# A change to a kernel

A Trainium2 kernel in raw Bass. Each change is traced through the code before it is run; then its result is given, and at the end why.

## The inputs

From the reference program:

~~~python
D_MODEL = 1024
BATCH = 1
SEQ = 256
DEPTH = 1
DEC_BATCH = 1
DEC_SEQ = 2048
PAST_LEN = 128
ATT_HEADS = 8
KV_HEADS = 2
HEAD_DIM = 64
GQA_GROUP = ATT_HEADS // KV_HEADS
ATT_W = ATT_HEADS * HEAD_DIM
WINDOW = 128
BLOCK = 128
N_BUCKETS = 32
MAX_DIST = 128
HY_CH = D_MODEL - ATT_W
SHORT_K = 3
FILTER_HIDDEN = 64
N_BANDS = 16
POS_DIM = 1 + 2 * N_BANDS
FAST_DECAY_PCT = 0.3
SLOW_DECAY_PCT = 1.5
DECAY_TARGET = 1e-2
IN_W = 3 * HY_CH + (ATT_HEADS + 2 * KV_HEADS) * HEAD_DIM
D_FF = -(-8 * D_MODEL // (3 * 256)) * 256
EPS = 1e-6
kernel_name = "hymba_style_hyena_window_gqa_encoder"
_drawn_inputs = setup_inputs
def setup_inputs(seed: int = 0) -> dict:
    key = jax.random.key(seed)
    ks = jax.random.split(key, 24)
    nrm = lambda k, shape, s: jax.random.normal(k, shape, jnp.float32) * s
    return {
        "x_prompt": nrm(ks[0], (BATCH, SEQ, D_MODEL), 1.0),
        "x_sample": nrm(ks[1], (DEC_BATCH, DEC_SEQ, D_MODEL), 1.0),
        "norm1": 1.0 + nrm(ks[2], (DEPTH, D_MODEL), 0.02),
        "w_in": nrm(ks[3], (DEPTH, D_MODEL, IN_W), D_MODEL ** -0.5),
        "conv_w": nrm(ks[4], (DEPTH, SHORT_K, 3 * HY_CH), SHORT_K ** -0.5),
        "conv_b": nrm(ks[5], (DEPTH, 3 * HY_CH), 0.02),
        "f_w1": nrm(ks[6], (DEPTH, POS_DIM, FILTER_HIDDEN), POS_DIM ** -0.5),
        "f_b1": nrm(ks[7], (DEPTH, FILTER_HIDDEN), 0.02),
        "f_freq": 1.0 + nrm(ks[8], (DEPTH, FILTER_HIDDEN), 0.02),
        "f_w2": nrm(ks[9], (DEPTH, FILTER_HIDDEN, FILTER_HIDDEN), FILTER_HIDDEN ** -0.5),
        "f_b2": nrm(ks[10], (DEPTH, FILTER_HIDDEN), 0.02),
        "f_w3": nrm(ks[11], (DEPTH, FILTER_HIDDEN, 2 * HY_CH), FILTER_HIDDEN ** -0.5),
        "hy_skip": nrm(ks[12], (DEPTH, HY_CH), 1.0),
        "q_gain": 1.0 + nrm(ks[13], (DEPTH, HEAD_DIM), 0.02),
        "k_gain": 1.0 + nrm(ks[14], (DEPTH, HEAD_DIM), 0.02),
        "sink": nrm(ks[15], (DEPTH, ATT_HEADS), 0.5),
        "rel_bias": nrm(ks[16], (N_BUCKETS, ATT_HEADS), 0.5),
        "hy_gain": 1.0 + nrm(ks[17], (DEPTH, HY_CH), 0.02),
        "at_gain": 1.0 + nrm(ks[18], (DEPTH, ATT_W), 0.02),
        "w_out": nrm(ks[19], (DEPTH, D_MODEL, D_MODEL), D_MODEL ** -0.5),
        "norm2": 1.0 + nrm(ks[20], (DEPTH, D_MODEL), 0.02),
        "w_gate_up": nrm(ks[21], (DEPTH, D_MODEL, 2 * D_FF), D_MODEL ** -0.5),
        "w_down": nrm(ks[22], (DEPTH, D_FF, D_MODEL), D_FF ** -0.5),
    }
def setup_inputs(seed=0):
    import zlib
    import numpy as np
    out = dict(_drawn_inputs(seed))
    spreads = {}
    factors = {'conv_b': 3.008,
     'f_b1': 3.137,
     'f_freq': 5.406,
     'f_b2': 2.736,
     'q_gain': 5.386,
     'k_gain': 5.625,
     'sink': 8.0,
     'hy_gain': 5.013,
     'at_gain': 5.449,
     'norm2': 5.226}
    for name, (base, spread) in spreads.items():
        noise = np.random.default_rng([zlib.crc32(name.encode()), seed]).standard_normal(out[name].shape)
        drawn = base * np.exp(spread * noise) if base else spread * noise
        out[name] = __import__('jax').numpy.asarray(drawn.astype(out[name].dtype))
    for name, factor in factors.items():
        out[name] = (out[name] * factor).astype(out[name].dtype)
    return out
~~~

## The kernel

This version passes the check below. Parts that the changes do not touch are left out, as marked.

~~~python
import math
from contextlib import ExitStack
import concourse.bass as bass
from concourse import mybir
P = 128
D = 1024
KT = D // P
LS, LP = 2048, 256
T = LS + LP
NTT = T // P
CH = 384
NCH = T // CH
# ... lines 13 to 27 left out
SB0 = 16512
# ... lines 29 to 76 left out
def woven(main, side):
    for _ in main:
        next(side, None)
    for _ in side:
        pass
class Place:
    def __init__(self, nc, tag, base):
        self.nc, self.tag, self.end = nc, tag, base
    def sb(self, name, shape, dt=F32):
        size = 4 * math.prod(shape[1:]) if dt != BF16 else 2 * math.prod(shape[1:])
        held = self.nc.alloc_sbuf_tensor_at(f"{self.tag}_{name}", shape, dt, offset=self.end)
        self.end += (size + 31) // 32 * 32
        return held
def front(nc, ctx, early, x, w_in, norm1, conv, gains, block_ones, ident_in, z, f_w1, f_w2, f_w3, f_cols, skip, decay, fwd, inv, p_fwd, p_inv, dft16,
# ... lines 91 to 97 stand in the diff
        return 8 if r < NG else 10
    def first_unit(r):
        return 8 * r if r <= NG else 8 * NG + 10 * (r - NG)
    def event(r, i, c):
        return 2 * (first_unit(r) + i) + c
# ... lines 103 to 107 left out
        return event(r, i, c) if r < NG else 2 * NU + 2 * CT * (r - NG) + 2 * x0_tile(i) + c
    def other_number(r, i, c):
        return 12 * (r - NG) + 2 * (i - 2) + c
# ... lines 111 to 117 stand in the diff
        return [(0, P, 0), (P, CH, 1)] if split_chunk(r, c) else [(0, CH, 0)]
    def x0_stores(r, k, c):
# ... lines 120 to 126 stand in the diff
        return 7 * r - (r >= NG) + j
    def last_turn(n):
        return turn_number(n // GT, n % GT)
    def unit_of(e):
        for r in range(ROUNDS):
            if e < 2 * first_unit(r + 1):
                return r, e // 2 - first_unit(r), e % 2
# ... lines 134 to 138 left out
        rd, i, c = unit_of(e)
# ... lines 140 to 147 left out
    def columns(n):
# ... lines 149 to 152 left out
        if i < 2 or i >= 8:
            return [(x0_tile(i) * P, P, 0)]
        if i < 6:
# ... lines 156 to 162 stand in the diff
                norm_rows(n)
        norm(0)
        norm(1)
        weights(0)
        turn(0, 0)
        norm(2)
        turn(0, 1)
# ... lines 170 to 176 stand in the diff
            else:
                norm(GT - 2)
            turn(r, 3)
            norm(GT * r + GT - 1)
            if r:
                yield
            for i in range(units_of(r)):
                n = first_unit(r) + i
                if n + 1 < UN:
                    weights(n + 1)
                now[0] = event(r, i, 0)
                u_turn(now[0])
                first_half(r, i, 0)
# ... lines 190 to 194 left out
                if i == 0:
                    turn(r, 5)
                second_half(r, i, 0)
                evict(r, i, 0)
                if i == 0 and peeks(r):
                    turn(r, 6)
                if 1 <= i <= 4 and r < ROUNDS - 1:
                    norm(GT * r + GT + i)
                if i == end and r < ROUNDS - 1:
                    turn(r + 1, 0)
                yield
                now[0] = event(r, i, 1)
                u_turn(now[0])
                first_half(r, i, 1)
# ... lines 209 to 214 stand in the diff
                if i < end or r == ROUNDS - 1:
                    evict(r, i, 1)
                    yield
    def nothing(*_):
        pass
    r = Room(nc, ctx, "pr")
    pr = Place(nc, "pr", SB0)
    xhi = pr.sb("xhi", [P, KT, WD], F32R)
    xlo = pr.sb("xlo", [P, KT, WD], F32R)
    raw = pr.sb("raw", [P, 2, KT, P])
    whi = pr.sb("whi", [P, 2, KT, P], F32R)
    wlo = pr.sb("wlo", [P, 2, KT, P], F32R)
    xs = pr.sb("xs", [P, 5, D])
# ... lines 228 to 236 left out
    cx_at = pr.end
# ... lines 238 to 299 left out
    rows_at = ir.end
    rows = ir.sb("rows", [P, 2, HY])
    bias = ir.sb("bias", [P, HEADS, CH])
    bias_end = ir.end
    kept_on = Place(nc, "am", qp.end)
# ... lines 305 to 312 left out
    kvst = [Place(nc, "pr", at).sb(name, [P, 2, CH], F32R) for name, at in (("kvst_a", ust_at), ("kvst_b", gbc_at))]
    held = Room(nc, early, "pr")
    acc = held.ps("acc", [P, 2, 512])
    turned = held.ps("turned", [P, 2, 512])
    gen = held.ps("gen", [P, 4, 512])
    gbc_in, ident_here, consts = r.sem("gbc_in"), r.sem("ident_here"), r.sem("consts")
    set_up, warm, gain_ready, edge_high, edge_low = r.sem("set_up"), r.sem("warm"), r.sem("gain_ready"), r.sem("edge_high"), r.sem("edge_low")
    x_in = r.sems("x_in", 5)
    summed, rooted, inverted, scaled = (r.sem(n) for n in ("summed", "rooted", "inverted", "scaled"))
    x_turned, x_high, x_low = r.sem("x_turned"), r.sem("x_high"), r.sem("x_low")
    x_copied, x_saved = r.sem("x_copied"), r.dma_sem("x_saved")
    raw_in, w_high, w_low = r.sems("raw_in", 2), r.sem("w_high"), r.sem("w_low")
    unit_done, hyena_out, other_out = r.sem("unit_done"), r.sem("hyena_out"), r.sem("other_out")
# ... lines 326 to 355 left out
    free_again = f.own + [*us_in, u_high, u_low, u_spectral, uo_re, uo_im, *ha_in, *hk_in, ha_high, ha_low, h_spectral, y_summed, y_high,
                          gbc_in, consts, gain_ready, warm, set_up, ident_here, summed, rooted, inverted, scaled, x_turned]
    def turned_rows(rd, j, h):
# ... lines 359 to 364 stand in the diff
        return w % 2 == 1 and w < 2 * N2
    def thirds(tile64):
        return tile64.rearrange("p (a c) -> p a c", a=3)
    def half_of(tile64, half):
        return tile64[:, HT * half:HT * half + HT]
    def side(now, wave, wave_mid, wave_end, made_step, weigh_step, prompt, first_eighth, eighth,
             first_u, u_step, product_step, return_step, first_z, z_step, eighth_parts, z_parts, opening):
        while now[0] < 2:
# ... lines 373 to 444 left out
    def sync(sp, opening):
        def bring_x(n):
            if 5 <= n < NTT + 5:
                sp.wait_ge(x_saved, 16 * (n - 4))
            if n >= 5:
                sp.wait_ge(x_low, 2 * last_turn(n - 5) + 2)
            sp.dma_start(xs[:, n % 5, :], x[n * P:(n + 1) * P, :] if n < NTT else xkeep_dram[n - NTT]).then_inc(x_in[n % 5], 16)
        def save_x(rd, j):
            n = GT * rd + j
            if n < NTT:
                if n:
                    sp.wait_ge(x_saved, 16 * n)
                sp.wait_ge(x_copied, 2 * n + 2)
                sp.dma_start(xkeep_dram[n], xs[:, n % 5, :]).then_inc(x_saved, 16)
# ... lines 459 to 468 left out
        def turn(rd, j):
            if 1 <= j < GT:
                save_x(rd, j - 1)
            if 2 <= j < GT:
                refill(rd, j - 2)
# ... lines 474 to 477 left out
        def weights(n):
# ... lines 479 to 486 left out
        def store(rd, i, c):
# ... lines 488 to 494 left out
            elif i < 6:
                m = query_number(rd, i, c)
                sp.wait_ge(normed, m + 1)
                sp.dma_start(qk_dram[i - 2, :, to:to + CH], oc[:, m % 2, :]).then_inc(q_out[m % 2], 16)
            elif i == 6:
                sp.wait_ge(k_low, 2 * g + c + 1)
                sp.dma_start(k2_dram[:, :, to:to + CH].rearrange("b p c -> p b c"), kvst[c][:].bitcast(F32)).then_inc(kv_stored[c], 16)
        def store_rows(m):
            tok, k = (GT * (m // 8) + 3 * (m % 2)) * P, m % 8 // 2
            sp.wait_ge(u_copied, m + 1)
            sp.dma_start(u_rows[tok:tok + CH, k * P:(k + 1) * P].rearrange("(j p) c -> p j c", p=P), ust[:, m % 2]).then_inc(u_stored[m % 2], 16)
        def second_half(rd, i, c):
# ... lines 507 to 617 left out
        for dst, src in ((zt[:], z), (w1[:], f_w1), (w2[:], f_w2), (cols[:], f_cols), (w3in[0:64, 0], f_w3[:, 0:HY]),
                         (w3in[0:64, 1], f_w3[:, HY:2 * HY]), (w3in[64:128, 1], f_w3[:, HY:2 * HY])):
            sp.dma_start(dst, src).then_inc(f_consts, 16)
# ... lines 621 to 627 stand in the diff
            store(ROUNDS - 1, units_of(ROUNDS - 1) - 1, c)
    def gpsimd(pool, opening):
        def evict(rd, i, c):
            if rd < NG and i % 2:
                n = CH + 2 if split_chunk(rd, c) else CH
                pool.wait_ge(hyena_out, hyena_number(rd, i, c) + 1)
                pool.tensor_tensor(cx[:, 1, c, 0:n], cx[:, 0, c, 0:n], cx[:, 1, c, 0:n], ALU.mult).then_inc(gated, 1)
        def wave(half, layer):
            if half == 0:
                if layer == 0:
                    pool.wait_ge(f_consts, 16 * 7)
                    pool.tensor_tensor(w3[0:64, 0, :], w3in[0:64, 0, :], w3in[0:64, 1, :], ALU.add).then_inc(w3_sum, 1)
                    pool.tensor_tensor(w3[0:64, 1, :], w3in[0:64, 0, :], w3in[0:64, 1, :], ALU.subtract).then_inc(w3_sum, 1)
# ... lines 641 to 701 left out
        def product_step(j):
# ... lines 703 to 708 left out
            pool.tensor_tensor(yf[:, 0, :], pa[:, 0, :], pb[:, 1, :], ALU.subtract).then_inc(y_summed, 1)
# ... lines 710 to 741 left out
                    pool.dma_start(early_k[64 * d:64 * d + 64, 0].rearrange("p b g c -> p (b g) c"), k2_dram.rearrange("b (g p) c -> p (b g) c", g=2)[:, :, 0:T // 3]).then_inc(k_first, 16)
        y_samples = y_rows[0:LS].rearrange("(a b) c -> b a c", b=N2)
        bring_table(0)
# ... lines 745 to 751 stand in the diff
        peeks_so_far, tiles_so_far, u_turns_so_far, v_turns_so_far = [0, 0], [0, 0], [0, 0], [0, 0]
        def bank_free(h):
            if peeks_so_far[h]:
                pe.wait_ge(x_low, peeks_so_far[h])
            if tiles_so_far[h]:
                pe.wait_ge(x_copied, tiles_so_far[h])
            if u_turns_so_far[h]:
                pe.wait_ge(u_copied, u_turns_so_far[h])
            if v_turns_so_far[h]:
# ... lines 761 to 770 stand in the diff
                for k in range(4):
                    last = pe.transpose(turned[:, h, k * P:(k + 1) * P], xs[:, n % 5, (4 * h + k) * P:(4 * h + k + 1) * P], ident[:])
                last.then_inc(x_turned, 1)
                if j < GT:
                    tiles_so_far[h] = 2 * n + h + 1
                else:
                    peeks_so_far[h] = 2 * turn_number(rd, j) + h + 1
        def v_turn(rd, c):
# ... lines 779 to 781 left out
            for j in range(3):
                last = pe.transpose(turned[:, c, j * P:(j + 1) * P], vc[:, c, j * P:(j + 1) * P], ident[:])
            last.then_inc(v_turned, 1)
            v_turns_so_far[c] = 2 * (rd - NG) + c + 1
        def u_turn(e):
# ... lines 787 to 800 left out
        def square_sums(m):
# ... lines 802 to 806 left out
            pe.matmul(turned[:, m % 2, 0:CH], ones[:], sq[:, m % 2, :], start=True, stop=True).then_inc(sums, 1)
        def half_chunk(rd, i, c, ks):
            n, o = first_unit(rd) + i, window(rd, c)
            for k in ks:
                last = triple(pe, acc[:, c, 0:o.stop - o.start], (whi[:, n % 2, k, :], wlo[:, n % 2, k, :]),
                              (xhi[:, k, o], xlo[:, k, o]), k == 0, k == KT - 1)
            return last
# ... lines 814 to 822 stand in the diff
                before = unit_of(e - 2)
                if is_hyena(before[0], before[1]):
                    pe.wait_ge(hyena_out, hyena_number(*before) + 1)
# ... lines 826 to 828 left out
        def second_half(rd, i, c):
            half_chunk(rd, i, c, range(4, KT)).then_inc(unit_done, 1)
# ... lines 831 to 956 left out
        def turn_bias(n):
# ... lines 958 to 960 left out
            if n >= 2:
                pe.wait_ge(bias_out, n - 1)
            pe.matmul(gen[:, 2 + n % 2, 0:CH], fl[:], fallen[:, n, :], start=True, stop=True).then_inc(flipped, 1)
# ... lines 964 to 970 stand in the diff
        def norm(n):
            act.wait_ge(x_in[n % 5], 16 * (n // 5 + 1))
            if n:
# ... lines 974 to 976 left out
            act.activation(junk[:], xs[:, n % 5, :], ACT.Square, accum_out=stat[:, n % 2, 0:1]).then_inc(summed, 1)
            act.wait_ge(summed, n + 1)
            act.activation(stat[:, n % 2, 1:2], stat[:, n % 2, 0:1], ACT.Sqrt, scale=1.0 / D, bias=eps[:]).then_inc(rooted, 1)
        def weights(n):
            act.wait_ge(raw_in[n % 2], 32 * (n // 2 + 1))
            if n >= 2:
                act.wait_ge(unit_done, 2 * (n - 1))
# ... lines 984 to 1002 stand in the diff
                        act.wait_ge(x_copied, 2 * n + h + 1)
                    else:
# ... lines 1005 to 1013 stand in the diff
                g, c = was[0] - NG, was[1]
                act.wait_ge(v_turned, 2 * g + c + 1)
                act.wait_ge(kv_stored[c], 16 * (2 * g + 1))
                act.copy(kvst[c][:, 0, :], turned[:, c, 0:CH]).then_inc(v_high, 1)
# ... lines 1018 to 1023 left out
            act.copy(ust[:, m % 2], turned[:, m % 2, 0:CH].rearrange("p (j c) -> p j c", j=3)).then_inc(u_copied, 1)
        def root(m):
# ... lines 1026 to 1028 left out
            act.activation(rt[:, m % 2, :], turned[:, m % 2, 0:CH], ACT.Sqrt, scale=1.0 / HD, bias=eps[:]).then_inc(roots, 1)
        def evict(rd, i, c):
            act.wait_ge(unit_done, event(rd, i, c) + 1)
# ... lines 1032 to 1072 left out
            if i == 7:
# ... lines 1074 to 1082 left out
                act.copy(kvst[c][:, 0, :], oc[:, c, :]).then_inc(k_high, 1)
        def wave(half, layer):
            if half == 0 and layer == 0:
                act.wait_ge(w3_sum, 4)
                act.copy(w3hi[:], w3[:]).then_inc(w3_high, 1)
        def wave_end(half, layer):
# ... lines 1089 to 1099 left out
            act.copy(feat[64:128, t, 0:1], feat[0:64, t, 0:1]).then_inc(feat_first, 1)
# ... lines 1101 to 1103 left out
        def feature_high(t):
            if t >= 2:
                act.wait_ge(made, t - 1)
            act.copy(fhi[:, t % 2, :], feat[:, t, :]).then_inc(f_high, 1)
        def part_out(w):
# ... lines 1109 to 1111 left out
            act.copy(out[:, w % 2, 0, :], gen[:, 2, :]).then_inc(copied_a, 1)
            if whole(w):
                act.wait_ge(spectral, 2 * w + 2)
                act.copy(out[:, w % 2, 1, :], gen[:, 3, :]).then_inc(copied_v, 1)
        def made_step(t):
            if t:
# ... lines 1118 to 1120 left out
                act.copy(hhi[:, (t - 1) % 2], h[:]).then_inc(h_high, 1)
# ... lines 1122 to 1130 left out
        def eighth_high(n):
# ... lines 1132 to 1135 left out
            act.copy(sahi[:, n // 2 % 2, o], sa[:, n // 2 % 2, o]).then_inc(a_high, 1)
# ... lines 1137 to 1139 left out
        def eighth(t, c):
# ... lines 1141 to 1147 left out
            act.copy(sout[:, t % 2, 0, :], gen[:, 2 * (t % 2), :]).then_inc(out_a, 1)
        def u_part(t):
# ... lines 1150 to 1152 left out
            act.copy(uhi[:, t % 2], us[:, t % 2]).then_inc(u_high, 1)
        def first_u():
            u_part(0)
        def u_step(t):
# ... lines 1157 to 1160 left out
            act.copy(uo[:, t % 2, 0, :], gen[:, 2 * (t % 2), :]).then_inc(uo_re, 1)
            if t == N2 - 1:
                u_part(t + 2)
        def octet_high(t):
# ... lines 1165 to 1167 left out
            act.copy(ahi[:, t % 2], ha[:, t % 2]).then_inc(ha_high, 1)
        def y_part(j):
# ... lines 1170 to 1175 left out
            act.copy(yhi[:, j % 2], yf[:]).then_inc(y_high, 1)
# ... lines 1177 to 1181 left out
        def return_step(j):
            if j == NJ - 2:
                y_part(NJ - 1)
            if j >= 1:
                o = j - 1
                for c in range(2):
# ... lines 1188 to 1190 left out
                    act.copy(zo[:, o % 2, c, :], gen[:, 2 + c, :]).then_inc(z_copied, 1)
        def z_part(t):
# ... lines 1193 to 1195 left out
            act.copy(zhi[:, t % 2], iz[:, t % 2]).then_inc(z_high, 1)
        def z_parts():
            z_part(0)
        def z_step(t):
# ... lines 1200 to 1203 left out
                act.wait_ge(rows_stored[t % 2], 16 * (t // 2))
            act.copy(rows[:, t % 2, :], gen[:, t % 2, :]).then_inc(rows_copied, 1)
        act.wait_ge(set_up, 1)
# ... lines 1207 to 1213 stand in the diff
        def norm(n):
            if n == 0:
                dve.wait_ge(gbc_in, 16)
# ... lines 1217 to 1219 left out
            dve.scalar_tensor_tensor(xs[:, n % 5, :], xs[:, n % 5, :], stat[:, n % 2, 2:3], gbc[:], ALU.mult, ALU.mult).then_inc(scaled, 1)
        def weights(n):
            dve.wait_ge(w_high, n + 1)
            dve.tensor_tensor(wlo[:, n % 2], raw[:, n % 2], whi[:, n % 2].bitcast(F32), ALU.subtract).then_inc(w_low, 1)
        def turn(rd, j):
            q = turn_number(rd, j)
            if rd and j == 0:
                dve.wait_ge(unit_done, 2 * first_unit(rd) - 1)
                if rd == NG:
# ... lines 1229 to 1247 stand in the diff
            dve.wait_ge(recips, m + 1)
            oc_free(dve, m)
            if m == 0:
# ... lines 1251 to 1253 left out
        def evict(rd, i, c):
            if is_hyena(rd, i):
                j = hyena_number(rd, i, c)
                n = CH + 2 if split_chunk(rd, c) else CH
# ... lines 1258 to 1265 left out
            if rd >= NG and i == 7:
                dve.wait_ge(k_high, 2 * (rd - NG) + c + 1)
                dve.tensor_tensor(kvst[c][:, 1, :], oc[:, c, :], kvst[c][:, 0, :].bitcast(F32), ALU.subtract).then_inc(k_low, 1)
        def u_turn(e):
            was = v_event(e - 3)
            if was is not None:
                g, c = was[0] - NG, was[1]
                dve.wait_ge(v_high, 2 * g + c + 1)
                dve.tensor_tensor(kvst[c][:, 1, :], turned[:, c, 0:CH], kvst[c][:, 0, :].bitcast(F32), ALU.subtract).then_inc(v_low, 1)
# ... lines 1275 to 1288 left out
        def wave_mid(half, layer):
            a, w = half_of(arg, half), half_of(turns, half)
            if layer and half == 0:
                dve.wait_ge(w3_high, 1)
                dve.tensor_tensor(w3lo[:], w3[:], w3hi[:].bitcast(F32), ALU.subtract).then_inc(w3_low, 1)
# ... lines 1294 to 1300 left out
        def feature_low(t):
            dve.wait_ge(f_high, t + 1)
            dve.tensor_tensor(flo[:, t % 2, :], feat[:, t, :], fhi[:, t % 2, :].bitcast(F32), ALU.subtract).then_inc(f_low, 1)
# ... lines 1304 to 1315 left out
        def weigh_step(t):
            if t:
                dve.wait_ge(h_high, t)
                dve.tensor_tensor(hlo[:, (t - 1) % 2], h[:], hhi[:, (t - 1) % 2].bitcast(F32), ALU.subtract).then_inc(h_low, 1)
# ... lines 1320 to 1334 left out
        def eighth_low(n):
            s, o = n // 2 % 2, slice(n % 2 * 2, n % 2 * 2 + 2)
            dve.wait_ge(a_high, n + 1)
            dve.tensor_tensor(salo[:, s, o], sa[:, s, o], sahi[:, s, o].bitcast(F32), ALU.subtract).then_inc(a_low, 1)
# ... lines 1339 to 1350 left out
        def u_part(t):
            dve.wait_ge(u_high, t + 1)
            dve.tensor_tensor(ulo[:, t % 2], us[:, t % 2], uhi[:, t % 2].bitcast(F32), ALU.subtract).then_inc(u_low, 1)
# ... lines 1354 to 1363 left out
        def octet_low(t):
            dve.wait_ge(ha_high, t + 1)
            dve.tensor_tensor(alo[:, t % 2], ha[:, t % 2], ahi[:, t % 2].bitcast(F32), ALU.subtract).then_inc(ha_low, 1)
        def y_part(j):
            dve.wait_ge(y_high, j + 1)
            dve.tensor_tensor(ylo[:, j % 2], yf[:], yhi[:, j % 2].bitcast(F32), ALU.subtract).then_inc(y_low, 1)
# ... lines 1370 to 1384 left out
        def z_part(t):
            dve.wait_ge(z_high, t + 1)
            dve.tensor_tensor(zlo[:, t % 2], iz[:, t % 2], zhi[:, t % 2].bitcast(F32), ALU.subtract).then_inc(z_low, 1)
# ... lines 1388 to 1391 left out
        def z_step(t):
# ... lines 1393 to 1397 left out
            if 6 <= t < 6 + HEADS:
                dve.wait_ge(flipped, t - 5)
                dve.tensor_copy(bias[:, t - 6, :], gen[:, 2 + t % 2, 0:CH]).then_inc(bias_out, 1)
        dve.memset(eps[:], EPS).then_inc(set_up, 1)
        for part in (xhi, xlo):
# ... lines 1403 to 1409 stand in the diff
        engine.wait_ge(handed_on, 1)
        engine.wait_ge(unit_done, 2 * first_unit(ROUNDS))
        engine.wait_ge(inverse_done, N2)
# ... lines 1413 to 1423 left out
    def unit_before_last(engine):
        engine.wait_ge(unit_done, 2 * first_unit(ROUNDS) - 2)
    def last_unit(engine):
        engine.wait_ge(unit_done, 2 * first_unit(ROUNDS))
# ... lines 1428 to 1439 left out
    def x0_first(engine):
        for c in range(2):
            for s in range(2):
                engine.wait_ge(x0_out[s][c], 16 * x0_stores(ROUNDS - 1, 0, c))
    def settled(engine):
        for c in range(2):
            engine.wait_ge(kv_stored[c], 16 * 2 * NG)
            engine.wait_ge(rows_stored[c], 8 * N2)
# ... lines 1448 to 1454 stand in the diff
def mixers(nc, ctx, middle, spare, carried, steps, sink, w_hy, w_at, hy_gain, at_gain, qk_dram, k2_dram, v2_dram, y_rows, x0_dram, x, h_dram, norm2, xt_dram, used_up):
    NS = LS // P
    NB = NTT
# ... lines 1458 to 1461 left out
        return P if n in (0, NS) else 0
    def units(n):
        return 2 * keys(n)[1] if n < NB else 4
    def unit_base(n):
        return sum(units(m) for m in range(n))
# ... lines 1467 to 1482 left out
    def weight_at(n, i):
        k = i if n == 0 else 4 + i if n == 1 else KT
        return k if k < KT else None
# ... lines 1486 to 1489 left out
    r = Room(nc, ctx, "am", spare)
    ident, bias, q, kk, q_first, k_first, zones = carried
    finished, settled, evicted, returned_all, unit_before_last, last_unit, attention_out, q_stored, rows_out, kv_out, x0_first = steps
# ... lines 1493 to 1499 stand in the diff
    raw = hx = z2.sb("raw", [P, 2, D])
    raw_a = Place(nc, "am", zones[2]).sb("raw_a", [P, 4, D])
    q_next = Place(nc, "am", zones[5]).sb("q_next", [P, HEADS, P])
    raw_b = Place(nc, "am", zones[5] + 4 * D).sb("raw_b", [P, 2, D])
    x0 = z2.sb("x0", [P, 2, CT, P])
    yhi, ylo = z3.sb("yhi", [P, 2, KT, P], F32R), z3.sb("ylo", [P, 2, KT, P], F32R)
# ... lines 1506 to 1510 left out
    sq = z4.sb("sq", [P, KT, P])
    vs2 = z5.sb("vs2", [P, 2, 6, P], F32R)
    yr = z5.sb("yr", [P, 2, HY])
    xs = z6.sb("xs", [P, D])
# ... lines 1515 to 1526 left out
    turn = held.ps("turn", [P, 2, 512])
# ... lines 1528 to 1533 left out
    turned, p_high, p_low, weighted, outed = (r.sem(n) for n in ("turned", "p_high", "p_low", "weighted", "outed"))
# ... lines 1535 to 1538 left out
    powers, rooted2, recips2, scaled2, x_turned, x_kept, x_out = (*(r.sem(n) for n in ("powers", "rooted2", "recips2", "scaled2", "x_turned", "x_kept")), r.sems("x_out", 2))
# ... lines 1540 to 1552 left out
    def sync(sp):
# ... lines 1554 to 1574 left out
        def bring_h(t):
# ... lines 1576 to 1578 left out
            else:
                sp.wait_ge(w_low, KT - 1 + t)
# ... lines 1581 to 1637 left out
    def gpsimd(pool):
# ... lines 1639 to 1660 left out
        def hyena_low(t):
# ... lines 1662 to 1664 left out
            pool.tensor_tensor(ylo[:, t % 2, 0:CT], yp[:], yhi[:, t % 2, 0:CT].bitcast(F32), ALU.subtract).then_inc(yh_low, 1)
            pool.wait_ge(yh_low, t + 1)
        def attention_low(t):
# ... lines 1668 to 1670 left out
            pool.tensor_tensor(ylo[:, t % 2, CT:KT], ao[:, t % 2], yhi[:, t % 2, CT:KT].bitcast(F32), ALU.subtract).then_inc(ya_low, 1)
# ... lines 1672 to 1680 left out
        def scale_row(t):
            pool.wait_ge(recips2, t + 1)
            if t:
                pool.wait_ge(x_turned, 2 * t)
            pool.tensor_scalar(xs[:], hx[:, t % 2, :], scale2[:, t % 2, 2:3], None, ALU.mult).then_inc(scaled2, 1)
# ... lines 1686 to 1729 left out
    def tensor(pe):
# ... lines 1731 to 1737 left out
        def score_head(n, h):
# ... lines 1739 to 1751 left out
            while at < k0 + nk:
                c, end = at // 6, min(k0 + nk, at // 6 * 6 + 6)
# ... lines 1754 to 1758 left out
        def turn_unit(n, i):
# ... lines 1760 to 1767 left out
            last.then_inc(turned, 1)
# ... lines 1769 to 1792 left out
        def turn_row(t, q):
# ... lines 1794 to 1797 left out
            last.then_inc(x_turned, 1)
# ... lines 1799 to 1808 left out
        def mix_step(t, step):
# ... lines 1810 to 1812 left out
            if step == 0:
                pe.wait_ge(yh_low, t + 1)
                pe.wait_ge(ya_low, t + 1)
                if t == 0:
                    pe.wait_ge(w_low, KT)
# ... lines 1818 to 1860 left out
    def scalar(act):
        def q_part(n):
# ... lines 1863 to 1868 left out
            act.copy(qs[:, n % 2], q_next[:] if n == 1 else q[:]).then_inc(q_high, 1)
# ... lines 1870 to 1878 left out
        def p_part(n, i):
            u, b = unit_base(n) + i, banks[("unit", n, i)]
            act.wait_ge(turned, u + 1)
            if u >= 2:
                act.wait_ge(weighted, u - 1)
            act.copy(phi[:, u % 2, :], turn[:, b, :]).then_inc(p_high, 1)
        def out_half(n, half):
# ... lines 1886 to 1890 left out
            act.copy(ao[rows, n % 2], acc[rows, half, :].rearrange("p (j c) -> p j c", j=4)).then_inc(outed, 1)
        def denominators(n):
# ... lines 1893 to 1895 left out
            act.copy(rdt[:], turn[:, banks[("rd", n)], :].rearrange("p (j c) -> p j c", j=4)).then_inc(rd_copied, 1)
        def hyena_high(t):
# ... lines 1898 to 1902 left out
            act.copy(yhi[:, t % 2, 0:CT], yp[:]).then_inc(yh_high, 1)
# ... lines 1904 to 1906 left out
        def attention_high(t):
# ... lines 1908 to 1910 left out
            act.copy(yhi[:, t % 2, CT:KT], ao[:, t % 2]).then_inc(ya_high, 1)
            act.activation(sq[:, CT:KT], ao[:, t % 2], ACT.Square).then_inc(squared, 1)
# ... lines 1913 to 1919 left out
        def power(t):
            act.wait_ge(added, 4 * t + 4)
            if t:
                act.wait_ge(x_turned, 2 * t)
            act.activation(xs[:], hx[:, t % 2, :], ACT.Square, accum_out=scale2[:, t % 2, 0:1]).then_inc(powers, 1)
# ... lines 1925 to 1984 left out
    def vector(dve):
        def q_part(n):
            lower = slice(64, 128)
            dve.wait_ge(q_high, n + 1)
            dve.tensor_tensor(qs[lower, n % 2], (q_next if n == 1 else q)[lower], qs[lower, n % 2].bitcast(F32), ALU.subtract).then_inc(q_low, 1)
        def bias_head(n, h):
            nk, o = keys(n)[1], bias_from(n)
            hidx = half_index(n, h)
            if h % 4 == 0 and hidx >= 3:
                was, half = (hidx - 3) // 2, (hidx - 3) % 2
                dve.wait_ge(turned, unit_base(was) + keys(was)[1] * (half + 1))
# ... lines 1996 to 2013 left out
        def p_part(n, i):
            u, b = unit_base(n) + i, banks[("unit", n, i)]
            dve.wait_ge(p_high, u + 1)
            dve.tensor_tensor(plo[:, u % 2, :], turn[:, b, :], phi[:, u % 2, :].bitcast(F32), ALU.subtract).then_inc(p_low, 1)
        def gate(t):
# ... lines 2019 to 2023 left out
            dve.tensor_tensor(yp[:], turn[:, banks[("y", t)], :].rearrange("p (k c) -> p k c", k=CT), x0[:, t % 2], ALU.mult).then_inc(gated, 1)
# ... lines 2025 to 2039 left out
        def keep(t, q):
            dve.wait_ge(x_turned, 2 * t + q + 1)
# ... lines 2042 to 2047 left out
        def weight_low(k):
            dve.wait_ge(w_high, k + 1)
            dve.scalar_tensor_tensor(wlo[:, k, :], weight_rows(k), gain[:, k:k + 1], whi[:, k, :].bitcast(F32), ALU.mult, ALU.subtract).then_inc(w_low, 1)
# ... lines 2051 to 2119 left out
        for at, use in enumerate(order):
# ... lines 2121 to 2124 left out
def swiglu(nc, ctx, spare, done, xt_dram, xsum_dram, h_dram, w_gate_up, w_down, y):
    NG, GT = 3, NTT // 3
# ... lines 2127 to 2141 left out
    scored, weighted, all_weighted, mixed, mix_added, x_out, h_out, x_turned, x_kept, handed_on, outed, rooted, row_scaled = done
    r = Room(nc, ctx, "ff", spare)
    def at(name, shape, where, dt=F32):
# ... lines 2145 to 2147 left out
    QUAD = [P, 4, WT // 2]
# ... lines 2149 to 2152 left out
    xhi = [at(f"xhi{x}", QUAD, spots["hi", x], F32R) for x in range(7)]
    xlo, xraw = zip(*(pair(f"xlo{x}", QUAD, spots["lo", x]) for x in range(7)))
# ... lines 2155 to 2175 left out
    x_in, x_summed, x_summed_too, x_high, x_low = r.sems("x_in", 7), r.sem("x_summed"), r.sem("x_summed_too"), r.sem("x_high"), r.sem("x_low")
# ... lines 2177 to 2197 left out
    def sync(sp):
# ... lines 2199 to 2208 left out
        def bring_x(g, x):
# ... lines 2210 to 2216 left out
            if g and x in SUMS:
                sp.dma_start(xraw[x][:], xsum_dram[g - 1, SUMS.index(x)]).then_inc(x_in[x], 16)
            else:
# ... lines 2220 to 2223 left out
                sp.dma_start(xraw[x][:], xt_dram[k:k + 4, :, o:o + WT // 2].rearrange("k p t -> p k t")).then_inc(x_in[x], 16)
# ... lines 2225 to 2250 left out
        def bring_h(g, j):
# ... lines 2252 to 2255 left out
            elif j == 3:
                sp.wait_ge(x_turned, 2 * NTT)
# ... lines 2258 to 2327 left out
    def gpsimd(pool):
        def sums(s):
# ... lines 2330 to 2336 left out
            pool.tensor_tensor(raw[:, S2], raw[:, S1], raw[:, A11], ALU.subtract).then_inc(w_summed, 1)
            pool.wait_ge(w_summed, 4 * s + 2)
            pool.tensor_tensor(raw[:, S3], raw[:, A11], raw[:, S3], ALU.subtract).then_inc(w_summed, 1)
            pool.wait_ge(w_summed, 4 * s + 3)
            pool.tensor_tensor(raw[:, S4], raw[:, A12], raw[:, S2], ALU.subtract).then_inc(w_summed, 1)
            pool.wait_ge(w_summed, 4 * s + 4)
        def sum_piece(q, late):
# ... lines 2344 to 2350 left out
            pool.tensor_tensor(t1, t3, b11, ALU.subtract).then_inc(piece_summed, 1)
            pool.wait_ge(piece_summed, 4 * n + 1)
            pool.tensor_tensor(t3, t2, t3, ALU.subtract).then_inc(piece_summed, 1)
            pool.wait_ge(piece_summed, 4 * n + 2)
            pool.tensor_tensor(t2, t2, t1, ALU.subtract).then_inc(piece_summed, 1)
            pool.wait_ge(piece_summed, 4 * n + 3)
            pool.tensor_tensor(t4, t4, t2, ALU.subtract).then_inc(piece_summed, 1)
# ... lines 2358 to 2381 left out
    def tensor(pe):
        def run(s):
            q, p = s // 2, s % 2
            g, before = q // NC, s - 1
            for at, (b, w, x) in enumerate(STEPS):
# ... lines 2387 to 2390 left out
                if s == first_of(g):
                    pe.wait_ge(x_low, 7 * g + at + 1)
# ... lines 2393 to 2434 left out
    def scalar(act):
        def copy_first(s):
# ... lines 2437 to 2439 left out
            act.copy(r1[:], bank(0)).then_inc(copied, 1)
# ... lines 2441 to 2443 left out
        def product_high(q, c):
# ... lines 2445 to 2447 left out
            act.copy(block(ahi, c), block(prod, c)).then_inc(a_high, 1)
# ... lines 2449 to 2759 left out
def _tables():
# ... lines 2761 to 2788 left out
    turn = 2 * np.pi * np.outer(n2, n2) / N2
# ... lines 2790 to 2810 left out
def kernel(**inputs):
# ... lines 2812 to 2835 left out
    got = run_bass_kernel_spmd(nc, [arrays], core_ids=[0]).results[0]["y"]
    return got[LS:].reshape(1, LP, D), got[:LS].reshape(1, LS, D)
~~~

## The check

Each version is built for the chip and then run in the instruction-level simulator with its race detector on. The run must end, and the outputs must be finite and agree with the reference within bounds. A version can fail by a data race, a semaphore race, a deadlock, NaN or inf, wrong values, a read of memory that it has not written, or a refusal by the build. The simulator fills memory that was never written with NaN and refuses most reads of bytes that still belong to an earlier tile.

## Change 1, to the kernel above

~~~diff
--- before.py
+++ after.py
@@ -91,7 +91,8 @@
           rel_bias, onehot, flip, row_dram, u_rows, y_rows, x0_dram, qk_dram, k2_dram, v2_dram, f_dram, kp_dram, k_dram, a_dram, z_dram, xkeep_dram):
     NG, ROUNDS = 3, 6
     GT = NTT // NG
-    WD = GT * P + 4
+    WD = GT * P + 6
+    OVER = CH + 2
     HT = T // 2
     NU = 24
     def units_of(r):
@@ -111,7 +112,7 @@
     def query_number(r, i, c):
         return 10 * (r - NG) + 2 * (i - 2) + c
     def window(r, c):
-        return slice(CH * c, CH * c + CH + (4 if r % NG == NG - 1 and c else 2))
+        return slice(OVER * c, OVER * c + CH + (4 if r % NG == NG - 1 and c else 2))
     def split_chunk(r, c):
         return r % NG == NG - 1 and c == 1
     def kept(r, c):
@@ -120,7 +121,13 @@
         g = r - NG
         return 2 * g + k // 2 if c == 0 or g < NG - 1 else 2 * g + k // 2 * 2
     def place(r, j):
-        return 1 + j * P + (r % NG == NG - 1 and j >= 4)
+        return 1 + j * P + 2 * (j >= 3) + (r % NG == NG - 1 and j >= 4)
+    def edges_high(r, at):
+        return sum(2 + (m > 0 and m != NG) for m in range(r)) + (r > 0 and r != NG) + at
+    def edges_low(r, at):
+        def left(m):
+            return 2 if m == NG else m > 0
+        return sum(left(m) + 2 + 2 * (not peeks(m)) for m in range(r)) + left(r) + (at if at < 2 else 2 + 2 * (not peeks(r)))
     def peeks(r):
         return r % NG < NG - 1
     def turn_number(r, j):
@@ -156,7 +163,7 @@
             base = 3 * HY + (i - 2) * HD
             return [(base, HD, 0), (base + 4 * HD, HD, HD)]
         return [(3 * HY + (HEADS + 2 * (i - 6)) * HD, P, 0)]
-    def course(now, norm_rows, weights, turn, u_turn, first_half, second_half, evict):
+    def course(now, norm_rows, weights, turn, edge, u_turn, first_half, second_half, evict):
         UN = first_unit(ROUNDS)
         def norm(n):
             if n < NTT:
@@ -170,7 +177,9 @@
         norm(3)
         for r in range(ROUNDS):
             end = units_of(r) - 1
-            turn(r, 2)
+            if r == 0:
+                turn(r, 2)
+            edge(r)
             if r:
                 evict(r - 1, units_of(r - 1) - 1, 1)
                 yield
@@ -209,6 +218,8 @@
                 if i == end and r < ROUNDS - 1:
                     turn(r + 1, 1)
                 yield
+                if i == end and r < ROUNDS - 1:
+                    turn(r + 1, 2)
                 second_half(r, i, 1)
                 if i == end and r == ROUNDS - 1:
                     yield
@@ -359,6 +370,8 @@
         if rd < NG and j == GT:
             return turned[:, h, :].rearrange("p (k c) -> p k c", k=4)
         return xs[:, (GT * rd + j) % 5, 512 * h:512 * h + 512].rearrange("p (k c) -> p k c", k=4)
+    def first_column(n):
+        return xs[:, n % 5, :].rearrange("p (k c) -> p k c", k=KT)[:, :, 0:1]
     mlp = gen[0:64, 0:3, 0:CH]
     NJ = NOCT + 2
     def whole(w):
@@ -621,7 +634,7 @@
         for s in range(2):
             sp.dma_start(dec[:, s, :], decay[s]).then_inc(dec_in[s], 16)
         now = [0]
-        woven(course(now, nothing, weights, turn, nothing, nothing, second_half, nothing),
+        woven(course(now, nothing, weights, turn, nothing, nothing, nothing, second_half, nothing),
               side(now, wave, nothing, nothing, made_step, nothing, nothing, first_eighth, eighth,
                    first_u, u_step, product_step, return_step, first_z, z_step, nothing, nothing, opening))
         for c in range(2):
@@ -745,7 +758,7 @@
         bring_table(1)
         pool.dma_start(g16[:], dft16).then_inc(g_in, 16)
         now = [0]
-        woven(course(now, nothing, nothing, nothing, nothing, nothing, nothing, evict),
+        woven(course(now, nothing, nothing, nothing, nothing, nothing, nothing, nothing, evict),
               side(now, wave, nothing, nothing, made_step, weigh_step, prompt, nothing, eighth,
                    first_u, u_step, product_step, return_step, first_z, z_step, nothing, nothing, opening))
     def tensor(pe, opening):
@@ -761,10 +774,13 @@
                 pe.wait_ge(v_low, v_turns_so_far[h])
         def turn(rd, j):
             n = GT * rd + j
-            if rd >= NG:
-                return
-            if n == NTT:
-                return
+            if rd < NG and n != NTT and j != 3:
+                turn_rows(rd, j)
+        def edge(rd):
+            if rd < NG:
+                turn_rows(rd, 3)
+        def turn_rows(rd, j):
+            n = GT * rd + j
             pe.wait_ge(scaled, n + 1)
             for h in range(2):
                 bank_free(h)
@@ -814,9 +830,8 @@
         def first_half(rd, i, c):
             e = event(rd, i, c)
             if i == 0:
-                pe.wait_ge(x_low, 2 * turn_number(rd, 4 if c == 0 else GT + peeks(rd)))
-                if rd and c == 0:
-                    pe.wait_ge(edge_low, (0, 1, 4, 6, 7, 10)[rd])
+                pe.wait_ge(x_low, 2 * turn_number(rd, 3 if c == 0 else GT + peeks(rd)))
+                pe.wait_ge(edge_low, edges_low(rd, 1 + c))
             if c == 0:
                 pe.wait_ge(w_low, first_unit(rd) + i + 1)
             if e >= 2:
@@ -964,7 +979,7 @@
         pe.wait_ge(ident_here, 16)
         pe.wait_ge(set_up, 5)
         now = [0]
-        woven(course(now, nothing, nothing, turn, u_turn, first_half, second_half, nothing),
+        woven(course(now, nothing, nothing, turn, edge, u_turn, first_half, second_half, nothing),
               side(now, wave, nothing, nothing, made_step, weigh_step, prompt, nothing, eighth,
                    nothing, u_step, product_step, return_step, nothing, z_step, nothing, nothing, opening))
     def scalar(act, opening):
@@ -984,19 +999,18 @@
             act.copy(whi[:, n % 2], raw[:, n % 2]).then_inc(w_high, 1)
         def turn(rd, j):
             q = turn_number(rd, j)
-            if rd and j < 2:
+            if rd and j < 3:
                 act.wait_ge(unit_done, 2 * first_unit(rd) - 1)
                 if j == 0 and rd != NG:
-                    act.copy(xhi[:, :, 0:1], xhi[:, :, GT * P:GT * P + 1].bitcast(F32)).then_inc(edge_high, 1)
+                    act.copy(xhi[:, :, 0:1], xhi[:, :, GT * P + 2:GT * P + 3].bitcast(F32)).then_inc(edge_high, 1)
             elif rd:
                 act.wait_ge(unit_done, 2 * first_unit(rd))
+            if j == 3:
+                act.wait_ge(x_high, 2 * q)
+                act.copy(xhi[:, :, OVER:OVER + 1], xhi[:, :, 3 * P:3 * P + 1].bitcast(F32)).then_inc(edge_high, 1)
             n = GT * rd + j
-            if rd >= NG:
-                act.wait_ge(x_in[n % 5], 16 * (n // 5 + 1))
-            elif j < GT:
-                for h in range(2):
-                    act.wait_ge(x_turned, 2 * q + h + 1)
-                    act.copy(xs[:, n % 5, 512 * h:512 * h + 512], turned[:, h, :]).then_inc(x_copied, 1)
+            if j != 3 and (j < GT or rd >= NG):
+                rows_here(rd, j)
             for h in range(2):
                 if rd < NG:
                     if j < GT:
@@ -1005,9 +1019,25 @@
                         act.wait_ge(x_turned, 2 * q + h + 1)
                 got = turned_rows(rd, j, h)
                 if j == GT:
-                    act.copy(xhi[:, 4 * h:4 * h + 4, GT * P + 1:GT * P + 2], got[:, :, 0:1]).then_inc(x_high, 1)
+                    act.copy(xhi[:, 4 * h:4 * h + 4, GT * P + 3:GT * P + 4], got[:, :, 0:1]).then_inc(x_high, 1)
                 else:
                     act.copy(xhi[:, 4 * h:4 * h + 4, place(rd, j):place(rd, j) + P], got).then_inc(x_high, 1)
+        def rows_here(rd, j):
+            n = GT * rd + j
+            if rd >= NG:
+                act.wait_ge(x_in[n % 5], 16 * (n // 5 + 1))
+                return
+            for h in range(2):
+                act.wait_ge(x_turned, 2 * turn_number(rd, j) + h + 1)
+                act.copy(xs[:, n % 5, 512 * h:512 * h + 512], turned[:, h, :]).then_inc(x_copied, 1)
+        def edge(rd):
+            rows_here(rd, 3)
+            n = GT * rd + 3
+            if rd:
+                act.wait_ge(unit_done, 2 * first_unit(rd) - 1)
+            if rd < NG:
+                act.wait_ge(x_copied, 2 * n + 2)
+            act.copy(xhi[:, :, OVER - 1:OVER], first_column(n)).then_inc(edge_high, 1)
         def u_turn(e):
             was = v_event(e - 3)
             if was is not None:
@@ -1207,7 +1237,7 @@
         act.activation(stat[:, 1, 1:2], eps[:], ACT.Sqrt).then_inc(warm, 1)
         act.wait_ge(warm, 1)
         now = [0]
-        woven(course(now, norm, weights, turn, u_turn, nothing, nothing, evict),
+        woven(course(now, norm, weights, turn, edge, u_turn, nothing, nothing, evict),
               side(now, wave, nothing, wave_end, made_step, weigh_step, prompt, nothing, eighth,
                    first_u, u_step, product_step, return_step, nothing, z_step, eighth_parts, z_parts, opening))
     def vector(dve, opening):
@@ -1229,19 +1259,27 @@
                     dve.memset(xhi[:, :, 0:1].bitcast(F32), 0.0).then_inc(edge_low, 1)
                     dve.memset(xlo[:, :, 0:1].bitcast(F32), 0.0).then_inc(edge_low, 1)
                 else:
-                    dve.tensor_copy(xlo[:, :, 0:1], xlo[:, :, GT * P:GT * P + 1].bitcast(F32)).then_inc(edge_low, 1)
-            if not peeks(rd) and j == 2:
-                dve.wait_ge(unit_done, 2 * first_unit(rd))
-                dve.memset(xhi[:, :, 4 * P + 1:4 * P + 2].bitcast(F32), 0.0).then_inc(edge_low, 1)
-                dve.memset(xlo[:, :, 4 * P + 1:4 * P + 2].bitcast(F32), 0.0).then_inc(edge_low, 1)
+                    dve.tensor_copy(xlo[:, :, 0:1], xlo[:, :, GT * P + 2:GT * P + 3].bitcast(F32)).then_inc(edge_low, 1)
+            if j == 3:
+                if rd:
+                    dve.wait_ge(unit_done, 2 * first_unit(rd))
+                dve.wait_ge(x_low, 2 * q)
+                dve.tensor_copy(xlo[:, :, OVER:OVER + 1], xlo[:, :, 3 * P:3 * P + 1].bitcast(F32)).then_inc(edge_low, 1)
+                dve.wait_ge(edge_high, edges_high(rd, 2))
+                if not peeks(rd):
+                    dve.memset(xhi[:, :, 4 * P + 3:4 * P + 4].bitcast(F32), 0.0).then_inc(edge_low, 1)
+                    dve.memset(xlo[:, :, 4 * P + 3:4 * P + 4].bitcast(F32), 0.0).then_inc(edge_low, 1)
             for h in range(2):
                 got = turned_rows(rd, j, h)
                 if j == GT:
-                    o, got = slice(GT * P + 1, GT * P + 2), got[:, :, 0:1]
+                    o, got = slice(GT * P + 3, GT * P + 4), got[:, :, 0:1]
                 else:
                     o = slice(place(rd, j), place(rd, j) + P)
                 dve.wait_ge(x_high, 2 * q + h + 1)
                 dve.tensor_tensor(xlo[:, 4 * h:4 * h + 4, o], got, xhi[:, 4 * h:4 * h + 4, o].bitcast(F32), ALU.subtract).then_inc(x_low, 1)
+        def edge(rd):
+            dve.wait_ge(edge_high, edges_high(rd, 1))
+            dve.tensor_tensor(xlo[:, :, OVER - 1:OVER], first_column(GT * rd + 3), xhi[:, :, OVER - 1:OVER].bitcast(F32), ALU.subtract).then_inc(edge_low, 1)
         def finish(m):
             dve.wait_ge(roots, m + 1)
             dve.reciprocal(rt[:, m % 2, :], rt[:, m % 2, :]).then_inc(recips, 1)
@@ -1403,7 +1441,7 @@
             dve.memset(part[:, :, 0:1].bitcast(F32), 0.0).then_inc(set_up, 1)
             dve.memset(part[:, :, WD - 2:WD].bitcast(F32), 0.0).then_inc(set_up, 1)
         now = [0]
-        woven(course(now, norm, weights, turn, u_turn, nothing, nothing, evict),
+        woven(course(now, norm, weights, turn, edge, u_turn, nothing, nothing, evict),
               side(now, wave, wave_mid, wave_end, made_step, weigh_step, prompt, nothing, eighth,
                    first_u, u_step, product_step, return_step, first_z, z_step, eighth_parts, z_parts, opening))
     def finished(engine):
@@ -1448,7 +1486,7 @@
             engine.wait_ge(q_out[c], 16 * 4 * NG)
             for s in range(2):
                 engine.wait_ge(x0_out[s][c], 16 * x0_stores(ROUNDS - 1, CT, c))
-    zones = SB0, cx_at, pr.end, rows_at, bias_end, kept_on.end
+    zones = SB0, cx_at - 128, pr.end - 128, rows_at, bias_end, kept_on.end
     carried = ident, bias, early_q, early_k, q_first, k_first, zones
     steps = finished, settled, evicted, returned_all, unit_before_last, last_unit, attention_out, q_stored, rows_out, kv_out, x0_first
     return r.own + f.own + y.own, free_again, (sync, gpsimd, tensor, scalar, vector), carried, steps
@@ -1493,7 +1531,7 @@
     z1, z2, z3, z4, z5, z6 = (Place(nc, "am", at) for at in zones)
     whi, wlo = z1.sb("whi", [P, KT, D], F32R), z1.sb("wlo", [P, KT, D], F32R)
     assert z1.end == 82048
-    z1.end = 82304
+    z1.end = 82432
     qs = z1.sb("qs", [P, 2, HEADS, P], F32R)
     prob = z1.sb("prob", [P, 3, 4, CH])
     phi, plo = z1.sb("phi", [P, 2, 4 * P], F32R), z1.sb("plo", [P, 2, 4 * P], F32R)
~~~

### Trace

1. The hunks, in order.
 - `WD` goes from GT*P+4 to GT*P+6 (GT = 6, so 772 to 774). `OVER` = 386.
 - `window` chunk 1 starts at 386, not 384. `place` adds 2 for j >= 3. `edges_high` and `edges_low` are new counts.
 - `course` takes `edge`. `turn(r, 2)` moves into the previous round's last unit, before `second_half(r, i, 1)`. `edge(r)` takes its old place.
 - `first_column` is new. The sync and gpsimd calls gain one `nothing`.
 - Tensor: `turn` skips j = 3, and `edge` does its transposes. `first_half` waits on x_low and edge_low change.
 - Scalar: `turn` waits for j < 3, copies column 768+2, and at j == 3 copies column 384 to 386. `rows_here` and `edge` are new.
 - Vector: the same for xlo, with the memsets moved from j == 2 to j == 3.
 - `zones[1]` and `zones[2]` lose 128 bytes; `z1.end` goes from 82304 to 82432.

2. Layout. Chunk 0 reads columns 0..385 and chunk 1 reads 386..771 (773 in the last group). Chunk 0 needs a left edge at 0, tokens 0..383 at 1..384, and token 384 at 385. `place(r,2)` = 257..384. `place(r,3)` = 1+384+2 = 387..514. Column 386 must be token 383, which is column 384 (`3 * P`), and column 385 (`OVER - 1`) must be the first token of tile 3. Both are what the copies name. Tile 5 ends at 387+383 = 770, so the next token is 771 = GT*P+3, the new peek column. The left edge of the next round is token 767 at column 770 = GT*P+2. All agree.

3. Last group (r % 3 == 2). Tile 4 is at 1+512+2+1 = 516, tile 3 ends at 514, so the gap is 515 = 4P+3, which is the memset column. Tile 5 ends at 771. Columns 772 and 773 are WD-2 and WD-1; `window` ends at 386+384+4 = 774. The old layout had the split's right edge at GT*P+2 = 770, in WD-2 = 770. Here column 772 is the zero, set at start. Column 771, however, is written by the peek in groups 0 and 1 and by tile 5 in group 2, never left as an edge. Good.

4. After group 2 comes r = 3 = NG: column 0 is zeroed by vector, with no copy by scalar, as before. Column 770 for r = 1, 2, 4, 5 comes from rounds with peeks, where tile 5 ends at 770. Good.

5. Space. xhi and xlo each are 8*774*4 = 24768 bytes against 24704: +64 each, a multiple of 32, so `cx_at` and `pr.end` move by 128. `zones` subtract 128, so z2 and z3 stay where they were and may overlap the tail of the pr regions by 128 bytes: z2 starts 128 below `cx_at`, that is inside whatever precedes cx. z1 starts at SB0 = 16512 and runs to 16512+65536 = 82048, then 82432. Previously 82304, so z1's later tiles move 128 up, along with the pr tiles that they overlay. z1's own end against z2's start: z2's base is unchanged in absolute terms while z1 grew by 128. z2's start, `cx_at - 128`, cannot be formed from the printed lines.

6. The 128 bytes under `cx_at`: what sits there before cx is one of lines 228 to 236, left out. z2's first tile is `raw = hx`, or what line 1499 declares. Its first writer's wait is unseen (`finished`, `evicted`). If the first load into z2 waits for `last_unit` or `evicted`, the tile under cx is also likely dead, but that rests on left-out lines. z3 begins 128 below the new pr.end, where the final pr tile's last 128 bytes lie; those are on unseen lines too.

7. Counts of edge_high. Round 0: `edge` gives 1, then turn j = 3 gives 2. Round 1: column 0 copy in turn(1,0) is 3, `edge(1)` 4, turn 3 is 5. `edges_high(1,1)` = 2+1+1 = 4. Round 3: `sum` for m = 0..2 is 2+3+3 = 8, plus 0, plus 1 = 9: edge is the 9th. Agree. All increments are on scalar.

8. Counts of edge_low. Round 0 (peeks): `edge` 1, column 386 copy 2. `edges_low(0,1)` = 1 and `(0,2)` = 2. Round 1: column 0 is 3, `edge` 4, copy 5: `edges_low(1,1)` = 2+1+1 = 4. Round 2: 6, 7, 8, memsets 9, 10; `edges_low(2,2)` = 2+3+1+4 = 10. Round 3: two memsets 11, 12, `edge` 13: sum 2+3+5 = 10, left 2, at 1 gives 13. All increments are on vector.

9. x_low waits in `first_half`. For c == 0 tiles 0..2 are needed: 2*turn_number(rd,3) = 2*(7r - (r>=NG) + 3)... With r = 5, turn_number counts 7 turns for peek rounds and 6 for round 2; for r = 5, 35-1 = 34 = 7+7+6+7+7. Good. At c = 1, GT + peeks covers all.

10. Does turn(r+1, 2) overwrite columns that are still read? It writes xhi 257..384 in the previous round's last unit. The final unit's c = 1 reads 386 on, so only c = 0 readers matter. Scalar waits `unit_done` 2*first_unit(rd)-1, which is the c = 0 half of the last unit. Closed for xhi; for xlo, vector follows `x_high`, after the same wait. `edge` writes column 385, also c = 0's, under the same wait. The old window overlap that forbade this is gone.

11. Does the column-386 copy overwrite live data? Scalar j == 3 with rd waits `unit_done` 2*first_unit(rd), full. Vector's xlo copy waits the same. Its source, column 384 of xhi, waits `x_high` 2*q, tile 2 in. Vector's copy of xlo 384 waits `x_low` 2*q. Closed. The memset of xhi 515 on vector waits `edge_high` only after that `unit_done`, and for round 2 precedes tile 3's x_high wait. In group 2 column 515 was round 1's tile 4 data, read by units done. Scalar's tile 4 write covers 516..643 and tile 3's 387..514: no overlap. Round 3: `place(3,4)` = 515, written by scalar after unit_done of round 2.

12. Column 770 to column 0 copies: turn(rd,0) reads xhi 770, written by turn(rd-1,5). Scalar wrote it itself, and the c = 0 unit_done implies an x_low wait covering all tiles from round rd-1 unit 0's c = 1. The overwrite of column 770 comes later, after full unit_done, on scalar's own turn(rd,5), many waits on. For vector's xlo likewise, same engine with x_low waits between.

13. Column 384 of xhi is read by scalar in turn j = 3 and rewritten in the next round's turn 2, after unit_done, whose c = 1 units waited `edge_low` 10-style counts; vector's second increment comes after `x_low` but not `edge_high` until its next line. For round 0: edge_low 2 fires before the `edge_high` wait. So does the c = 1 matmul know scalar's xhi copy to 386 is done? It waits x_low for all turns, and x_low of tile 3 follows vector's `edge_high` 2 wait. Closed.

14. c = 0 readers of xhi 385: vector's `edge` waits `edge_high` edges_high(rd,1) before its increment, and the matmul waits edge_low. Closed.

15. `first_column(n)` source. For rd < NG, `edge` on scalar does `rows_here`, copying the transposed rows to xs, then waits x_copied 2*n+2 = both halves, then reads. Layout: turned[:, h, k*128:...] holds k-tile transposes, so xs as [P, KT, P] matches, column 0 = first token. Vector reads xs after edge_high, which follows x_copied. For rd >= NG xs is loaded by x_in from xkeep, saved from the transposed rows. n = 6*rd+3; up to 33.
 x_in: round 3's tile 3 is n = 21, slot 1, loaded when `x_low` of n-5 = 16 is reached. `edge(3)` is in the course before turn(3,3), and bring_x is issued by sync in `refill`, partly left out. Waited load: last_turn(16) = round 2, j = 4. That is done well before. For j = 3 of round r the slot was used by tile n-5 = round r-1's j = 4. No cycle.

16. Reading xs too early or overwriting it: bring_x(n+5) waits x_low of last_turn(n), tile 3's own turn, and vector's `edge` read precedes that in order and completes before x_low, given vector's intervening waits. Scalar's read is followed by edge_high, waited by vector. save_x waits x_copied 2*n+2, issued by sync in turn(rd,4). In sync, turn(r+1,2) moved to the last unit too: it does save_x(rd,1) and refill(rd,0). refill(rd,0) brings tile n+5 or so, after x_low of turn(rd,0), which vector issues earlier. Order in sync against `second_half(r,i,1)` and stores is the deadlock question: turn(r+1,2) needs c = 0 done, x_copied of tile 1, and the x_saved of earlier tiles.

17. Tensor: turn(r+1,2) precedes `second_half(r, i, 1)`, so the transposes for tile 2 enter mid accumulation in acc, different banks (`turned`). It waits `scaled` n+1 with n = 6(r+1)+2, up to 14+. Which norm is that? norm(GT*r+GT+i) for i = 1..4 gives norms 1..4 of the next round in units 1..4, and norm(GT*r+GT-1) is the 5th tile; tile 0 of the next round is line 174's `norm`, left out or peek. Tile 2 is normed in unit 2, tile 3 in unit 3: both before. `bank_free(h)` waits x_low/x_copied of earlier turns, which scalar issues in turn(r+1,1) after `unit_done` c = 0, emitted before. No cycle. For scalar, turn(r+1,2) waits only -1 count, not the unit_done that follows. Good.

18. `bank_free` after `edge`: tiles_so_far must record tile 3. `turn_rows(rd, 3)` sets it to 2n+h+1. Scalar's x_copied for tile 3 is issued in `edge`, then tile 4 in turn. Order by n holds: tile 2, 3, 4. The peek and turn(0,6) then use turn_number. x_turned order: tensor increments at turn 2, edge (3), turn 4; scalar waits 2*turn_number(rd,3)+h+1 in order. In turn j = 3 scalar reads `turned_rows`, whose xs path is for j < GT. The wait for j < GT is x_copied 2n+h+1, met.

19. Bank sharing: `turned` also serves u_turn and v_turn. The edge happens before evict(r-1,...), u_turn records u_turns_so_far on pe. pe's `edge(r)` at round start may wait u_copied for u_turns issued earlier; scalar issues the ust copy in its own u_turn before. Same course order on all engines. Then `evict(r-1,end,1)` on scalar now sits after `edge(r)`, which waits `x_turned` from pe's `edge`; pe's edge waits bank_free: tile 2's x_copied, issued in scalar's turn(r,2), earlier. No cycle. In round 3+ pe has no edge work. square_sums and v_turn in rounds 3+: scalar's `edge(rd)` waits x_in and unit_done only.
 Vector `edge` waits edge_high before evict(r-1); fine.

20. Matmul operand rules. Window widths: 386 and 388, at columns 0 and 386. F32R moving width even, starts even. Writes to xhi as F32R: `act.copy` from `first_column`, fp32, and from bitcast F32; vector tensor_copy with a bitcast input into F32R xlo, as the old line had. Legal on SBUF. The start memset writes `WD - 2:WD` = 772..773 and column 0: set_up remains 5.

21. evict and later waits using old windows: `hyena` widths CH+2 with cx are window-relative, left unchanged since each chunk's width is the same. Old chunk 0 window was 0..385 and chunk 1 384..769, token content equal to the new.

22. Does anything else wait on edge_low or edge_high, or read xhi columns by number? half_chunk uses window. Printed lines show no other; `free_again` does not list the edges. The tail waits `finished` cover unit_done.

23. Weighing: ordering and counts close on printed lines. The riskiest access is vector's column 386 write, closed by `dve.wait_ge(unit_done, 2 * first_unit(rd))`. What stays open is the 128-byte shift of `zones` in step 5 and step 6, whose neighbours are left out. The subtraction keeps z2 and z3 at their earlier addresses, which suggests a fitted layout, while a race with the tile now ending there is possible. The forecast is a pass.

Verdict before the run: it passes the check (chance of passing: 72 in 100).

### Result

The version passed the check. It also gave the right result on a Trainium2 chip.

## Why change 1 passed

A near version failed with a data race:

~~~text
RaceCondition: Single-core race (core 0)
READ(pr_xs_54) without proper synchronization with prior op WRITE(pr_xs_54) that updates pr_x_in4 to 80, but this READ only waited on pr_x_in4 >= 64. The prior op is SDMA packets on HWDGE queue of SP (qSPDynamicHW) engines 0,1,2,3,4,5,6,7,8,9,10,11,12,13,14,15 (#178 on engine 0).
Prior Instruction I-550 :  SP DMACopy wait:S[pr_x_low]>=44 out=[dt.float32@pr_xs_54_set+4096:[[5120, 128], [1, 1024]]] in=[dt.float32@xkeep_dram_set+786432:[[1024, 128], [1, 1024]]] queue=qSPDynamicHW mode=Copy oob_is_err=True cce_op=AluOpType.bypass single_packet=False ant_dge_precooked=True  update:S[pr_x_in4]+=16
[cut]
~~~

From that version to this one:

~~~diff
--- before.py
+++ after.py
@@ -1010,5 +1010,5 @@
                 act.copy(xhi[:, :, OVER:OVER + 1], xhi[:, :, 3 * P:3 * P + 1].bitcast(F32)).then_inc(edge_high, 1)
             n = GT * rd + j
-            if j < GT and j != 3:
+            if j != 3 and (j < GT or rd >= NG):
                 rows_here(rd, j)
             for h in range(2):
@@ -1487,5 +1487,5 @@
             for s in range(2):
                 engine.wait_ge(x0_out[s][c], 16 * x0_stores(ROUNDS - 1, CT, c))
-    zones = SB0, cx_at, pr.end, rows_at, bias_end, kept_on.end
+    zones = SB0, cx_at - 128, pr.end - 128, rows_at, bias_end, kept_on.end
     carried = ident, bias, early_q, early_k, q_first, k_first, zones
     steps = finished, settled, evicted, returned_all, unit_before_last, last_unit, attention_out, q_stored, rows_out, kv_out, x0_first
~~~

It could most easily have broken at the peek in rounds 3 and 4. There `turned_rows(rd, 6, h)` takes its rows from `xs[:, (GT * rd + j) % 5, ...]`, which SP reloads from `xkeep_dram`. The guard `if j != 3 and (j < GT or rd >= NG)` sends j = 6 into `rows_here`, whose `act.wait_ge(x_in[n % 5], 16 * (n // 5 + 1))` covers that load. The old code had this wait for every j when `rd >= NG`.

The near version's `if j < GT and j != 3` drops it. Its message fits exactly: the source offset 786432 is 6 tiles of 131072 elements, so n = 18 + 6 = 24, which is the round 3 peek, in slot 4. The load needs 16 * 5 = 80; its own `x_low` >= 44 is 2 * 21 + 2 for tile 19. The reader had waited only 64, tile 19's value. It is likely scalar's copy into `xhi` column `GT * P + 3`; the message does not name it. Vector waits `x_high`, so it inherits the order.

The deciding rule, from the message and the DMA skill page: data has landed only once the full semaphore count is awaited. The near version's effect on a chip: not run.

The rest holds because the chunks now have separate columns, so early writes of 257..385 need only the first half done.

The trace in hindsight. The forecast was right, but no step tested the guard that decides the near case: step 15 follows `x_in` only for tile 3, and step 18 is false at "whose xs path is for j < GT": `turned_rows` returns `turned` only for `rd < NG and j == GT`, so from round 3 on the peek reads `xs` too. The peek of rounds 3 and 4 was left unexamined.

Step 17 is false at "line 174's `norm`, left out or peek": the printed code there is `if r:` before `evict(r - 1, ...)`. No printed call norms tile 0 of the next round, so that call lies elsewhere in left-out lines. The step also gives `x_low` to scalar, but vector increments it.

Steps 7 to 14 rightly close the counts and the column reuse. Step 6 is false at "or what line 1499 declares": that line stands in the diff and puts `phi, plo` in `z1`, so `raw = hx` is the first tile of `z2`. Otherwise steps 5 and 6 rested on left-out lines; the pass settles the 128-byte overlap for the simulator, and the correct chip result agrees. Step 16's "tile n+5 or so" was a guess about the unseen `refill`.

To carry over. When waits are moved into a helper behind a new condition, list every case the old condition covered, here the peek `j == GT` in rounds that reload rows by DMA, and check that each still meets its wait for the full count.
